# A change to a kernel

A Trainium2 kernel in raw Bass for eight cores. Each change is traced through the code before it is run; then its result is given, and at the end why.

## The inputs

From the reference program:

~~~python
D_MODEL = 1024
BATCH = 8
SEQ = 2048
DEPTH = 1
DA_HEADS = 4
DA_HEAD_DIM = 64
DA_V_DIM = 2 * DA_HEAD_DIM
RET_HEADS = 4
RET_QK_DIM = 64
RET_V_DIM = 128
RET_CHUNK = 128
Q_BLOCK = 128
D_FF = 2816
ROPE_THETA = 10000.0
EPS = 1e-6
N_MOD = 9
DA_QK_W = DA_HEADS * 2 * DA_HEAD_DIM
DA_V_W = DA_HEADS * DA_V_DIM
RET_QK_W = RET_HEADS * RET_QK_DIM
RET_V_W = RET_HEADS * RET_V_DIM
IN_SPLITS = (DA_QK_W, DA_QK_W, DA_V_W, RET_QK_W, RET_QK_W, RET_V_W, RET_V_W, D_MODEL, D_MODEL)
IN_WIDTH = 2 * DA_QK_W + DA_V_W + 2 * RET_QK_W + 2 * RET_V_W + 2 * D_MODEL
def setup_inputs(seed: int = 0) -> dict:
    key = jax.random.key(seed)
    ks = jax.random.split(key, 32)
    f32 = jnp.float32
    L = DEPTH
    D = D_MODEL
    def nrm(k, shape, scale):
        return jax.random.normal(k, shape, f32) * scale
    def gain(k, shape):
        return 1.0 + 0.05 * jax.random.normal(k, shape, f32)
    base_logit = jnp.log(2.0 ** (5.0 + jnp.arange(RET_HEADS, dtype=f32)) - 1.0)
    offset = jax.random.randint(ks[2], (BATCH, 1), 0, 1024, dtype=jnp.int32)
    positions = jnp.arange(SEQ, dtype=jnp.int32)[None, :] + offset
    return {
        'x': nrm(ks[0], (BATCH, SEQ, D), 1.0),
        'c': nrm(ks[1], (BATCH, D), 1.0),
        'positions': positions,
        'w_ada': nrm(ks[3], (L, D, N_MOD * D), D ** -0.5),
        'b_ada': nrm(ks[4], (L, N_MOD * D), 0.02),
        'norm_ffn1': gain(ks[5], (L, D)),
        'ffn1_w1': nrm(ks[6], (L, D, D_FF), D ** -0.5),
        'ffn1_w3': nrm(ks[7], (L, D, D_FF), D ** -0.5),
        'ffn1_w2': nrm(ks[8], (L, D_FF, D), D_FF ** -0.5),
        'norm_mix': gain(ks[9], (L, D)),
        'w_in': nrm(ks[10], (L, D, IN_WIDTH), D ** -0.5),
        'b_merge': nrm(ks[11], (L, 2, D), 0.02),
        'da_q_gain': gain(ks[12], (L, DA_HEAD_DIM)),
        'da_k_gain': gain(ks[13], (L, DA_HEAD_DIM)),
        'da_lambda_q1': nrm(ks[14], (L, DA_HEAD_DIM), 0.1),
        'da_lambda_k1': nrm(ks[15], (L, DA_HEAD_DIM), 0.1),
        'da_lambda_q2': nrm(ks[16], (L, DA_HEAD_DIM), 0.1),
        'da_lambda_k2': nrm(ks[17], (L, DA_HEAD_DIM), 0.1),
        'da_subln': gain(ks[18], (L, DA_V_DIM)),
        'ret_decay_f': base_logit[None] + nrm(ks[19], (L, RET_HEADS), 0.1),
        'ret_decay_b': base_logit[None] + nrm(ks[20], (L, RET_HEADS), 0.1),
        'ret_norm': gain(ks[21], (L, RET_V_DIM)),
        'w_branch_a': nrm(ks[22], (L, DA_V_W, D), DA_V_W ** -0.5),
        'w_branch_r': nrm(ks[23], (L, RET_V_W, D), RET_V_W ** -0.5),
        'w_out': nrm(ks[24], (L, D, D), D ** -0.5),
        'norm_ffn2': gain(ks[25], (L, D)),
        'ffn2_w1': nrm(ks[26], (L, D, D_FF), D ** -0.5),
        'ffn2_w3': nrm(ks[27], (L, D, D_FF), D ** -0.5),
        'ffn2_w2': nrm(ks[28], (L, D_FF, D), D_FF ** -0.5),
    }
~~~

## The kernel

This version passes the check below. Parts that the changes do not touch are left out, as marked.

~~~python
import math
import numpy as np
import concourse.bass as bass
import concourse.mybir as mybir
from concourse.bass_utils import run_bass_kernel_spmd
F32 = mybir.dt.float32
BF16 = mybir.dt.bfloat16
I32 = mybir.dt.int32
AF = mybir.ActivationFunctionType
ALU = mybir.AluOpType
AX = mybir.AxisListType
D = 1024
S = 2048
NB = 8
DFF = 2816
NCH = D // 128
NFC = DFF // 128
NT = S // 128
# ... lines 19 to 26 left out
class Sig:
    def __init__(self, nc, name, table):
        self.sem = nc.alloc_semaphore(name)
# ... lines 30 to 32 left out
    def up(self, key=None, by=1):
        self.n += by
        self.now[key] = self.n
        return by
    def at(self, key):
        return 1 if self.known is None else self.known[key]
def write_program(nc, table):
    sigs = {}
    def sig(name):
        sigs[name] = Sig(nc, name, table)
        return sigs[name]
# ... lines 44 to 69 left out
    def view(off, dtype, shape, parts=128):
        n = math.prod(shape)
        es = DSIZE[dtype]
        assert off % 4 == 0 and off + n * es <= 207 * 1024, (off, shape)
        ap = arena.bitcast(dtype)[0:parts, off // es: off // es + n]
        if len(shape) == 2:
            ap = ap.rearrange("p (a b) -> p a b", a=shape[0])
        elif len(shape) == 3:
            ap = ap.rearrange("p (a b c) -> p a b c", a=shape[0], b=shape[1])
        elif len(shape) == 4:
            ap = ap.rearrange("p (a b c d) -> p a b c d", a=shape[0], b=shape[1], c=shape[2])
        return ap
# ... lines 82 to 88 left out
    K = 1024
    OFF_CONST = 64 * K
    OFF_FREE = 70 * K
    XT = view(0, F32, [NCH, S])
    at = [OFF_CONST]
# ... lines 94 to 97 left out
    ONESF = const(F32, [128]); IDB = const(BF16, [128])
# ... lines 99 to 110 left out
    ADP += [view(OFF_FREE + 84 * K + i * 4 * K, F32, [1024]) for i in range(5)]
    ACCA = [view(OFF_FREE + 122 * K + i * 4 * K, F32, [1024]) for i in range(2)]
    ADS = [view(OFF_FREE + 126 * K + i * 4 * K, F32, [1024]) for i in range(2)]
    HTG = view(OFF_FREE, BF16, [NCH, 1024])
    GT = view(OFF_FREE + 16 * K, BF16, [NFC, 1024])
    W1s = [view(OFF_FREE + 60 * K + i * 8 * K, BF16, [NCH, 256]) for i in range(3)]
    W3s = [view(OFF_FREE + 60 * K + i * 8 * K + 4 * K, BF16, [NCH, 256]) for i in range(3)]
    W2s = [view(OFF_FREE + 84 * K + i * 11 * K, BF16, [NFC, 256]) for i in range(2)]
    O_SCR = OFF_FREE + 106 * K
    SL = [view(O_SCR + i * 2 * K, F32, [512]) for i in range(2)]
    FSQ = [view(O_SCR + 4 * K + i * 2 * K, F32, [512]) for i in range(2)]
    FRS = [view(O_SCR + 8 * K + i * 2 * K, F32, [512]) for i in range(2)]
    FTM = [view(O_SCR + 12 * K + i * 2 * K, F32, [512]) for i in range(2)]
    FSQM = [view(OFF_FREE + 132 * K + i * 2 * K, F32, [512]) for i in range(2)]
    FSTM = view(OFF_FREE + 106 * K, F32, [512])
    FTMM = [view(OFF_FREE + 110 * K + i * 2 * K, F32, [512]) for i in range(2)]
    LQK = view(OFF_FREE + 134 * K, F32, [256]); PRD = view(OFF_FREE + 135 * K, F32, [128])
    POSI = view(OFF_FREE + 126 * K, I32, [512]); POSF = view(OFF_FREE + 122 * K, F32, [512])
    KI = view(OFF_FREE + 126 * K, I32, [512]); WM = view(OFF_FREE + 126 * K, F32, [512])
    KF = view(OFF_FREE + 128 * K, F32, [512])
    COSC = [view(OFF_FREE + o * K, F32, [512]) for o in (124, 120)]
    SINC = [view(OFF_FREE + o * K, F32, [512]) for o in (130, 108)]
    HTH = [view(OFF_FREE + i * 16 * K, BF16, [NCH, 1024]) for i in range(2)]
# ... lines 134 to 140 stand in the diff
    ZSb = [view(OFF_FREE + (122 + i * 2) * K, F32, [512]) for i in range(2)]
    ZRb = [view(OFF_FREE + (126 + i * 2) * K, F32, [512]) for i in range(2)]
    ZCb = [view(OFF_FREE + (130 + i * 2) * K, F32, [512]) for i in range(2)]
    ZNb = view(OFF_FREE + 134 * K, BF16, [2, 512])
    ZDb = [view(OFF_FREE + (49 + i * 2) * K, F32, [512]) for i in range(2)]
    O_EP = OFF_FREE + 110 * K
    ACS = view(O_EP, F32, [8, 129])
    T1e = view(O_EP + 4 * K + 256, F32, [4, 128]); Oe = view(O_EP + 6 * K + 256, F32, [4, 128])
    ONe = view(O_EP + 8 * K + 256, BF16, [4, 128])
    RC = view(O_EP + 9 * K + 256, F32, [4, 2]); RL = view(O_EP + 9 * K + 288, F32, [4])
    RSE = view(O_EP + 9 * K + 320, F32, [4])
    RQT = view(OFF_FREE + 100 * K, BF16, [2, S]); RKT = view(OFF_FREE + 108 * K, BF16, [2, S])
    YT = view(OFF_FREE + 100 * K, BF16, [4, S])
    VR = view(OFF_FREE + 32 * K, BF16, [NT, 512]); SG = view(OFF_FREE + 116 * K, BF16, [NT, 512])
    RB = view(OFF_FREE + 60 * K, BF16, [NT, 4, 128])
    MK = view(OFF_FREE + 48 * K, F32, [2, 2, 128]); XI = view(OFF_FREE + 50 * K, F32, [2, 2, 128])
    ST = [view(OFF_FREE + (52 + 2 * i) * K, F32, [4, 128]) for i in range(2)]
    JR = view(OFF_FREE + 52 * K, F32, [4, 128]); YG = view(OFF_FREE + 54 * K, BF16, [2, 4, 128])
    KZ = view(OFF_FREE + 132 * K, BF16, [2, 8, 64]); PR = view(OFF_FREE + 132 * K, BF16, [2, 2, 256])
    QX = [view(OFF_FREE + (56 + 2 * i) * K, BF16, [2, 2, 2, 128]) for i in range(2)]
    MG = [view(OFF_FREE + o * K, BF16, [S]) for o in (32, 36, 40, 44, 48, 124, 128, 132)]
    O_MW = [OFF_FREE + o * K for o in (76, 60)]
    MWA = [view(o, BF16, [NCH, 128]) for o in O_MW]
    MWR = [view(o + 2 * K, BF16, [NCH, 128]) for o in O_MW]
    MBA = [view(o + 4 * K, BF16, [4, 128]) for o in O_MW]
    MBR = [view(o + 5 * K, BF16, [4, 128]) for o in O_MW]
    SA = [view(OFF_FREE + (116 + i * 2) * K, F32, [512]) for i in range(2)]
    SR = [view(OFF_FREE + (120 + i * 2) * K, F32, [512]) for i in range(2)]
    WO = [view(OFF_FREE + o * K, BF16, [NCH, 256]) for o in (52, 56, 66, 70)]
    def ht(k, g):
        return HTH[g // 2][:, k, (g % 2) * 512:(g % 2 + 1) * 512]
    def ht_tile(k, tt):
        return HTH[tt // 8][:, k, (tt % 8) * 128:(tt % 8 + 1) * 128]
    CON, CONB, CON2 = sig('const_loaded'), sig('constb_loaded'), sig('const2_loaded')
    WAL = [[sig('wada_loaded%d_%d' % (g, k)) for k in range(NCH)] for g in range(2)]
    WSTL = [sig('wada_staged%d' % i) for i in range(2)]
    XL = [[sig('x_loaded%d_%d' % (h, c)) for c in range(NCH)] for h in range(2)]
# ... lines 178 to 184 stand in the diff
    SIC, ADA, EPC, MODS = sig('silu_c'), sig('ada_mm'), sig('eps_set'), sig('mod_step')
    ADV = sig('ada_scaled')
    FAD = sig('ffn_norm_add')
    NSQ, NSS = sig('norm_square'), sig('norm_sum')
    NLN, NRS, NMU, HTD = sig('norm_ln'), sig('norm_rs'), sig('norm_mult'), sig('norm_ht')
    NMUP = sig('norm_mult_pool')
    UPA, UPB, SIL, GLU, DWN, RES = (sig('up_a'), sig('up_b'), sig('silu'), sig('glu'), sig('down'), sig('residual'))
    LAMD, LAMA, ROD, ROA = sig('lam_dve'), sig('lam_act'), sig('rope_dve'), sig('rope_act')
    ZMM, ZSQ, ZSS, ZLN, ZRS, ZQN, ZCP = (sig('z_mm'), sig('z_square'), sig('z_sum'), sig('z_ln'), sig('z_rs'),
                                        sig('z_normed'), sig('z_copied'))
    ZRO, ZT1, ZT2, ZQK = sig('z_rot'), sig('z_cos'), sig('z_sin'), sig('z_done')
    ZT1P = sig('z_cos_pool')
    MSD = sig('qz_va_set')
    VMM, VCA, VCD, GCA = sig('v_mm'), sig('v_copied_act'), sig('v_copied_dve'), sig('gate_silu')
    SMM, EXP, PVM = sig('score_mm'), sig('exp'), sig('pv_mm')
    ACD, EPD, EPA = sig('acc_copied'), sig('epi_dve'), sig('epi_act')
    OTP, OCD = sig('o_transposed'), sig('o_copied')
    RSD, RSA = sig('ret_setup_dve'), sig('ret_setup_act')
    RTK, RKZ, RKV, RSC, RRB = (sig('ret_kt'), sig('ret_kz'), sig('ret_kv'), sig('ret_state'), sig('ret_state_bf'))
    RSM, RMK, RQX, RPV = sig('ret_score'), sig('ret_masked'), sig('ret_qx'), sig('ret_pv')
    RQZ = sig('ret_qx_zero')
    RSQ, RRD, RLN, RRS = sig('ret_square'), sig('ret_reduce'), sig('ret_ln'), sig('ret_rs')
    RYG, RTR, RYT = sig('ret_gated'), sig('ret_transposed'), sig('ret_done')
    MGA, MGB, MGC, MGD = sig('mg_a'), sig('mg_b'), sig('mg_ga'), sig('mg_gr')
    MSA, MSR, MM1, MM2, MMG = sig('mg_sa'), sig('mg_sr'), sig('mg_m1'), sig('mg_m2'), sig('merged')
    WOM = sig('wout_mm')
# ... lines 211 to 234 left out
    def sp_ada(sp):
        for i in range(2 * NCH, 9 * NCH):
# ... lines 237 to 239 left out
            elif i == 2 * NCH:
# ... lines 241 to 274 left out
    def pe_ada(pe, g):
        pe.wait_ge(ADV.sem, ADV.at((g, NCH - 1)))
        acc = ACCA[g] if g < 2 else ACCA[0]
        for j in range(8):
            mm = pe.matmul(ada_ps(g)[:, j:j + 1], lhsT=acc[:, j * 128:(j + 1) * 128], rhs=ONESF[:, 0:1],
                           start=True, stop=True)
        mm.then_inc(ADA.sem, ADA.up(g))
# ... lines 282 to 301 left out
    ADA_TERM = {place: (2 + i // NCH, i % NCH) for i, place in enumerate(ADA_PLACES)}
# ... lines 303 to 325 left out
    def act_square(act, n, g, c):
        x_ready(act, n, g, c)
        if c:
# ... lines 329 to 332 left out
            elif early(n, g):
                if c >= 2:
                    act.wait_ge(FAD.sem, FAD.at((n, g, c - 1)))
            elif c >= 3:
                act.wait_ge(FAD.sem, FAD.at((n, g, c - 2)))
            elif g % 2:
                act.wait_ge(FAD.sem, FAD.at((n, g - 1, NCH - 1)))
            elif n == 1:
# ... lines 341 to 349 left out
    def pe_square_sum(pe, n, g):
# ... lines 351 to 353 left out
        elif g % 2 and not late(n, g) and not early(n, g):
# ... lines 355 to 394 left out
    def pool_ffn(pool, n):
        i = n // 2
        for tg in range(2):
            for j in range(11):
# ... lines 399 to 401 left out
                elif tg:
                    pool.wait_ge(UPB.sem, UPB.at((n, 0, (9 + j if j < 2 else 8) * 2 + 1, 1)))
                elif n:
# ... lines 405 to 408 left out
                elif j == 1:
# ... lines 410 to 413 left out
            for j in range(4):
# ... lines 415 to 417 left out
                elif tg:
                    pool.wait_ge(DWN.sem, DWN.at((n, 0, (j + 2) * 2 + 1, 1)))
                elif n == 0:
# ... lines 421 to 424 left out
    def pe_ffn(pe, n):
# ... lines 426 to 431 left out
        for tg in range(2):
            for m in range(2 * NFC):
# ... lines 434 to 442 left out
                elif tg:
                    pe.wait_ge(GLU.sem, GLU.at((n, 0, NFC - 1, half)))
                elif n and m == 0:
                    pe.wait_ge(RES.sem, RES.at((1, NCH - 1, 2)))
                for k in range(NCH):
                    if m < 2:
                        pe.wait_ge(HTD.sem, HTD.at(((n, tg * 2 + half), k)))
                    mm = pe.matmul(ps(2 * q), lhsT=W1s[sl][:, k, fl * 128:(fl + 1) * 128],
                                   rhs=HTG[:, k, half * 512:(half + 1) * 512], start=(k == 0), stop=(k == NCH - 1))
                mm.then_inc(UPA.sem, UPA.up((n, tg, f, half)))
                if n and tg == 0 and m == 0:
                    pe.wait_ge(RES.sem, RES.at((1, NCH - 1, 3)))
                for k in range(NCH):
                    mm = pe.matmul(ps(2 * q + 1), lhsT=W3s[sl][:, k, fl * 128:(fl + 1) * 128],
                                   rhs=HTG[:, k, half * 512:(half + 1) * 512], start=(k == 0), stop=(k == NCH - 1))
                mm.then_inc(UPB.sem, UPB.up((n, tg, f, half)))
            if tg == 0:
                pe_square_sum(pe, n, 2)
            elif n == 0:
                pe_square_sum(pe, 1, 0)
            for d in range(NCH):
# ... lines 464 to 468 left out
                for half in range(2):
# ... lines 470 to 477 left out
                    for f in range(NFC):
                        mm = pe.matmul(ps(4 + half), lhsT=W2s[j % 2][:, f, dl * 128:(dl + 1) * 128],
                                       rhs=GT[:, f, half * 512:(half + 1) * 512], start=(f == 0), stop=(f == NFC - 1))
                    mm.then_inc(DWN.sem, DWN.up((n, tg, d, half)))
                    if n == 0 and tg and d == 0 and half == 0:
                        pe_square_sum(pe, 1, 1)
    def act_ffn(act, n):
# ... lines 485 to 495 left out
        for tg in range(2):
            for m in range(2 * NFC):
# ... lines 498 to 501 left out
                elif tg:
# ... lines 503 to 516 left out
            elif n == 0:
# ... lines 518 to 528 left out
    def dve_ffn(dve, n):
# ... lines 530 to 540 left out
        for tg in range(2):
# ... lines 542 to 575 left out
            elif n == 0:
# ... lines 577 to 616 left out
    def sp_tables(sp, br):
# ... lines 618 to 621 left out
        for key, dst, src in (('sin', SIN, SINC[br]), ('cos', COS, COSC[br])):
            sp.wait_ge(ROA.sem, ROA.at((br, key)))
# ... lines 624 to 627 left out
    def dve_tables(dve, br, part):
        def step(ins, key):
            ins.then_inc(ROD.sem, ROD.up((br, key)))
            dve.wait_ge(ROD.sem, ROD.at((br, key)))
        ang = COSC[br]
        if part == 0:
            if br == 0:
                dve.wait_ge(POL.sem, POL.at('in'))
                step(dve.tensor_copy(out=POSF, in_=POSI), 'posf')
            else:
                dve.wait_ge(FAD.sem, FAD.at((1, 1, NCH - 1)))
            step(dve.tensor_scalar(out=ang, in0=POSF, scalar1=INV[:, br:br + 1], scalar2=None, op0=ALU.mult), 'ang')
            step(dve.tensor_scalar(out=KI, in0=ang, scalar1=1.0 / TWO_PI, scalar2=None, op0=ALU.mult), 'ki')
            step(dve.tensor_copy(out=KF, in_=KI), 'kf')
            step(dve.scalar_tensor_tensor(out=ang, in0=KF, scalar=-CW1, in1=ang, op0=ALU.mult, op1=ALU.add), 'r1')
            step(dve.scalar_tensor_tensor(out=ang, in0=KF, scalar=-CW2, in1=ang, op0=ALU.mult, op1=ALU.add), 'r2')
            return
        dst, shift, w = ((SINC[br], 0.0, 's'), (COSC[br], math.pi / 2, 'c'))[part - 1]
        step(dve.tensor_scalar(out=dst, in0=ang, scalar1=shift, scalar2=None, op0=ALU.add), w + 'a')
        step(dve.tensor_scalar(out=KF, in0=dst, scalar1=PI_LO, scalar2=None, op0=ALU.is_gt), w + 'g')
        step(dve.tensor_scalar(out=WM, in0=dst, scalar1=-PI_LO, scalar2=None, op0=ALU.is_lt), w + 'l')
        step(dve.scalar_tensor_tensor(out=dst, in0=KF, scalar=-TWO_PI, in1=dst, op0=ALU.mult, op1=ALU.add), w + 'p')
        step(dve.scalar_tensor_tensor(out=dst, in0=WM, scalar=TWO_PI, in1=dst, op0=ALU.mult, op1=ALU.add), w + 'm')
        step(dve.tensor_scalar(out=dst, in0=dst, scalar1=PI_LO, scalar2=-PI_LO, op0=ALU.min, op1=ALU.max), w + 'x')
    def act_tables(act, br):
        act.wait_ge(ROD.sem, ROD.at((br, 'sx')))
        act.activation(out=SINC[br], in_=SINC[br], func=AF.Sin).then_inc(ROA.sem, ROA.up((br, 'sin')))
# ... lines 655 to 678 stand in the diff
        pool.dma_start(out=WS[sl][:, :, 0:w], in_=win_block(c0, w)).then_inc(WSL[sl].sem, WSL[sl].up(load, 16))
    def pair_units(pr):
        return [(load, hl, g) for gh in range(2) for load in (('q', pr), ('k', pr)) for hl in range(2)
                for g in (2 * gh, 2 * gh + 1)]
    ZBANK = (0, 1, 6)
    def pe_qk_product(pe, us, pr, i):
        load, hl, g = us[i]
        sl = SLOT[load]
        if hl == 0 and g == 0:
            pe.wait_ge(WSL[sl].sem, WSL[sl].at(load))
        if load == ('q', 0) and hl == 0:
            pe.wait_ge(HTD.sem, HTD.at(((1, g), NCH - 1)))
        if i >= 3:
            pe.wait_ge(ZQN.sem, ZQN.at(us[i - 3]))
        elif pr and i == 2:
            pe.wait_ge(ACD.sem, ACD.at((0, 1, 3, 2)))
        for k in range(NCH):
            mm = pe.matmul(ps(ZBANK[i % 3]), lhsT=WS[sl][:, k, hl * 128:(hl + 1) * 128], rhs=ht(k, g),
                           start=(k == 0), stop=(k == NCH - 1))
        mm.then_inc(ZMM.sem, ZMM.up(us[i]))
    def pe_qk(pe, pr):
        us = pair_units(pr)
# ... lines 701 to 720 left out
    def act_qk(act, pr):
# ... lines 722 to 724 left out
        for i in range(len(us) + 1):
            if i < len(us):
                act.wait_ge(ZMM.sem, ZMM.at(us[i]))
# ... lines 728 to 745 left out
    def dve_qk(dve, pr):
# ... lines 747 to 749 left out
        for i in range(len(us) + 1):
# ... lines 751 to 753 left out
                dve.wait_ge(ZRS.sem, ZRS.at(us[i]))
                gain = 0 if us[i][0][0] == 'q' else 1
                dve.scalar_tensor_tensor(out=ZNb[:, i % 2, :], in0=ps(ZBANK[i % 3]), scalar=GQK[:, gain:gain + 1],
                                         in1=ZRb[i % 2], op0=ALU.mult, op1=ALU.mult).then_inc(ZQN.sem, ZQN.up(us[i]))
            if i >= 1:
                u, b = us[i - 1], (i - 1) % 2
                load, hl, g = u
                dve.wait_ge(ZRO.sem, ZRO.at(u))
                dve.tensor_tensor(out=ZDb[b], in0=ps(4 + b), in1=SIN[:, tok(g)], op=ALU.mult).then_inc(
                    ZT2.sem, ZT2.up(u))
                dve.wait_ge(ZT1P.sem, ZT1P.at(u))
                dve.wait_ge(ZT2.sem, ZT2.at(u))
                dst = QT if load[0] == 'q' else KT
                dve.tensor_tensor(out=dst[:, hl, tok(g)], in0=ZCb[b], in1=ZDb[b], op=ALU.add).then_inc(
                    ZQK.sem, ZQK.up(u))
    def pool_qk(pool, pr):
        for i, u in enumerate(pair_units(pr)):
            if pr == 0 and i == 0:
                pool.wait_ge(TBL.sem, TBL.at(0))
            if pr == 0 and i < 8:
                pool_normed(pool, 1, 2 + i // 4, 2 * i % NCH + 1)
            pool.wait_ge(ZQN.sem, ZQN.at(u))
# ... lines 776 to 781 stand in the diff
            if i < len(us):
                load, _, g = us[i]
                sl = SLOT[load]
                if g == 0:
                    pe.wait_ge(WSL[sl].sem, WSL[sl].at(load))
                if i >= 3:
                    pe.wait_ge(ZCP.sem, ZCP.at(us[i - 3]))
                for k in range(NCH):
                    mm = pe.matmul(ps(i % 3), lhsT=WS[sl][:, k, 0:128], rhs=ht(k, g), start=(k == 0),
                                   stop=(k == NCH - 1))
                mm.then_inc(ZMM.sem, ZMM.up(us[i]))
            if i == 3:
                pe_da_out(pe, 1, 1, 3)
            if i >= 1:
                pe.wait_ge(ZCP.sem, ZCP.at(us[i - 1]))
                if i >= 3:
                    pe.wait_ge(ZT2.sem, ZT2.at(us[i - 3]))
                elif i == 2:
# ... lines 800 to 805 stand in the diff
            act.wait_ge(ZMM.sem, ZMM.at(u))
            if i >= 2:
                act.wait_ge(ZQK.sem, ZQK.at(us[i - 2]))
# ... lines 809 to 822 stand in the diff
            load, _, g = u
            dve.wait_ge(ZRO.sem, ZRO.at(u))
            dve.tensor_tensor(out=ZSb[i % 2], in0=ps(3 + i % 2), in1=SIN[:, tok(g)], op=ALU.mult).then_inc(
                ZT2.sem, ZT2.up(u))
            dve.wait_ge(ZT1P.sem, ZT1P.at(u))
            dve.wait_ge(ZT2.sem, ZT2.at(u))
            dst = RQT if load[0] == 'rq' else RKT
            dve.tensor_tensor(out=dst[:, load[1], tok(g)], in0=ZCb[i % 2], in1=ZSb[i % 2], op=ALU.add).then_inc(
                ZQK.sem, ZQK.up(u))
    GATE_TILES = [(('rg', i), tt) for i in range(2) for tt in range(NT)]
    def pe_gate(pe, i):
        load, tt = GATE_TILES[i]
        pe_tokens(pe, load, (tt,))
    def act_gate(act, i):
        load, tt = GATE_TILES[i]
        if i == 0:
            act.wait_ge(ZQK.sem, ZQK.at(RET_UNITS[-1]))
        act.wait_ge(VMM.sem, VMM.at((load, tt)))
        act.activation(out=SG[:, tt, load[1] * 256:(load[1] + 1) * 256], in_=ps(6 + tt % 2, 0, 256),
                       func=AF.Silu).then_inc(GCA.sem, GCA.up((load, tt)))
    def pe_tokens(pe, load, tiles=range(NT)):
        sl = SLOT[load]
        for tt in tiles:
            if tt == 0:
# ... lines 847 to 859 stand in the diff
                mm = pe.matmul(ps(6 + b, 0, 256), lhsT=ht_tile(k, tt), rhs=WS[sl][:, k, 0:256],
                               start=(k == 0), stop=(k == NCH - 1))
            mm.then_inc(VMM.sem, VMM.up((load, tt)))
    def act_tokens(act, load):
        for tt in range(0, NT, 2):
            act.wait_ge(VMM.sem, VMM.at((load, tt)))
            act.copy(out=v_dst(load, tt), in_=v_src(load, 0)).then_inc(VCA.sem, VCA.up((load, tt)))
    def dve_tokens(dve, load):
        for tt in range(1, NT, 2):
            dve.wait_ge(VMM.sem, VMM.at((load, tt)))
            dve.tensor_copy(out=v_dst(load, tt), in_=v_src(load, 1)).then_inc(VCD.sem, VCD.up((load, tt)))
    def v_dst(load, tt):
        return VA[:, tt, :, 0:128] if load[0] == 'v' else VR[:, tt, load[1] * 256:(load[1] + 1) * 256]
    def v_src(load, b):
        src = ps(6 + b, 0, 256)
        return src.rearrange("p (h d) -> p h d", h=2) if load[0] == 'v' else src
    DA_STEPS = [(hl, qg, kt) for hl in range(2) for qg in range(4) for kt in range(NT)]
    DA_RS, DA_OUT = 9, 11
    def pe_da_scores(pe, pr, i):
        hl, qg, kt = DA_STEPS[i]
        if i >= 2:
            pe.wait_ge(EXP.sem, EXP.at((pr,) + DA_STEPS[i - 2]))
        elif i == 0:
            pe.wait_ge(ZQK.sem, ZQK.at((('k', pr), 1, 3)))
        for m in range(2):
            rows = slice(m * 64, (m + 1) * 64)
            mm = pe.matmul(ps(2 * (i % 2) + m), lhsT=KT[rows, hl, chunk(kt)], rhs=QT[rows, hl, tok(qg)],
                           start=True, stop=True)
        mm.then_inc(SMM.sem, SMM.up((pr, hl, qg, kt)))
    def pe_da_pv(pe, pr, i):
        hl, qg, kt = DA_STEPS[i]
        pe.wait_ge(EXP.sem, EXP.at((pr, hl, qg, kt)))
        if i == 0:
            pe.wait_ge(VCA.sem, VCA.at((('v', pr), NT - 2)))
            pe.wait_ge(VCD.sem, VCD.at((('v', pr), NT - 1)))
            pe.wait_ge(MSD.sem, MSD.at(('va', pr)))
        for j in range(8):
# ... lines 897 to 900 left out
            mm = pe.matmul(ps(4 + j // 3, c, c + 129), lhsT=PT[:, i % 3, m, chunk(qt)], rhs=VA[:, kt, hl, 0:129],
                           start=(kt == 0 and j % 3 == 0), stop=(kt == NT - 1), skip_group_check=True)
        mm.then_inc(PVM.sem, PVM.up((pr, hl, qg, kt)))
# ... lines 904 to 924 left out
    def act_da(act, pr):
        for i, (hl, qg, kt) in enumerate(DA_STEPS):
# ... lines 927 to 929 left out
            if i >= 3:
                act.wait_ge(PVM.sem, PVM.at((pr,) + DA_STEPS[i - 3]))
            act.activation(out=PT[:, i % 3, :, :], in_=pp[i % 2].rearrange("p (m c) -> p m c", m=2), func=AF.Exp,
                           scale=0.125).then_inc(EXP.sem, EXP.up((pr, hl, qg, kt)))
    def dve_da(dve, pr):
        for hl in range(2):
            for qg in range(4):
                u = (pr, hl, qg)
                def step(ins, key):
                    ins.then_inc(EPD.sem, EPD.up(u + (key,)))
                    dve.wait_ge(EPD.sem, EPD.at(u + (key,)))
                dve.wait_ge(PVM.sem, PVM.at(u + (NT - 1,)))
                for b in range(3):
                    w = 3 if b < 2 else 2
                    dve.tensor_copy(out=ACS[:, 3 * b:3 * b + w, :],
                                    in_=ps(4 + b, 0, w * 129).rearrange("p (a b) -> p a b", a=w)).then_inc(
                        ACD.sem, ACD.up(u + (b,)))
                dve.wait_ge(ACD.sem, ACD.at(u + (2,)))
                acc = ACS.rearrange("p (t m) c -> p t m c", m=2)
                step(dve.reciprocal(out=RC, in_=acc[:, :, :, 128]), 'rc')
                step(dve.tensor_scalar(out=RL, in0=RC[:, :, 1], scalar1=NLAM[:, 0:1], scalar2=None, op0=ALU.mult), 'rl')
                dve.tensor_tensor(out=T1e, in0=acc[:, :, 1, 0:128], in1=RL.unsqueeze(2).to_broadcast([128, 4, 128]),
                                  op=ALU.mult).then_inc(EPD.sem, EPD.up(u + ('t1',)))
                step(dve.tensor_tensor(out=Oe, in0=acc[:, :, 0, 0:128], in1=RC[:, :, 0:1].to_broadcast([128, 4, 128]),
                                       op=ALU.mult), 't0')
                step(dve.tensor_tensor(out=Oe, in0=Oe, in1=T1e, op=ALU.add), 'o')
                step(dve.tensor_tensor(out=T1e, in0=Oe, in1=Oe, op=ALU.mult), 'sq')
                dve.tensor_reduce(out=RSE, in_=T1e, axis=AX.X, op=ALU.add).then_inc(EPD.sem, EPD.up(u + ('ss',)))
                dve.wait_ge(EPA.sem, EPA.at(u + ('rs',)))
                dve.tensor_tensor(out=ONe, in0=Oe, in1=RSE.unsqueeze(2).to_broadcast([128, 4, 128]),
                                  op=ALU.mult).then_inc(EPD.sem, EPD.up(u + ('out',)))
                dve.wait_ge(OTP.sem, OTP.at(u))
                dve.tensor_scalar(out=OAT[:, pr * 2 + hl, tok(qg)], in0=ps_bf4(7), scalar1=GSUB[:, 0:1], scalar2=None,
                                  op0=ALU.mult).then_inc(OCD.sem, OCD.up(u))
    def dve_da_ones(dve, pr):
# ... lines 965 to 971 stand in the diff
            dve.tensor_scalar(out=ST[0][:, (h % 2) * 2 + h // 2, :], in0=ET, scalar1=0.0, scalar2=LGN[:, 4 + h:5 + h], op0=ALU.min,
                              op1=ALU.mult).then_inc(RSD.sem, RSD.up('b'))
        dve.wait_ge(RSD.sem, RSD.at('b'))
        dve.tensor_tensor(out=MK4, in0=MK4, in1=ST[0], op=ALU.add).then_inc(RSD.sem, RSD.up('fb'))
        for di in range(2):
            dve.tensor_scalar(out=ZET[:, di * 4:(di + 1) * 4], in0=LG[:, di * 4:(di + 1) * 4], scalar1=JV[:, di:di + 1],
                              scalar2=None, op0=ALU.mult).then_inc(RSD.sem, RSD.up('zet'))
        dve.wait_ge(RSA.sem, RSA.at('mask'))
        dve.tensor_tensor(out=MK4, in0=MK4, in1=DG.unsqueeze(1).to_broadcast([128, 4, 128]), op=ALU.mult).then_inc(
            RSD.sem, RSD.up('mask'))
    def act_ret_setup(act):
        act.wait_ge(RSD.sem, RSD.at('fb'))
        act.activation(out=MK4, in_=MK4, func=AF.Exp).then_inc(RSA.sem, RSA.up('mask'))
        for pr in range(2):
            for di in range(2):
                act.activation(out=XI[:, pr, di, :], in_=XE[:, di, :], func=AF.Exp,
                               scale=LG[:, 8 + di * 2 + pr:9 + di * 2 + pr]).then_inc(RSA.sem, RSA.up('xi'))
        act.activation(out=GAM, in_=LG[:, 8:12], func=AF.Exp, scale=128.0).then_inc(RSA.sem, RSA.up('gam'))
        act.wait_ge(RSD.sem, RSD.at('zet'))
        act.activation(out=ZET, in_=ZET, func=AF.Exp).then_inc(RSA.sem, RSA.up('zet'))
    NSL = NT - 1
    def pe_rt_kt(pe, sl):
        if sl == 0:
            pe.wait_ge(ZQK.sem, ZQK.at(RET_UNITS[-1]))
        if sl >= 2:
            pe.wait_ge(RKZ.sem, RKZ.at(sl - 2))
        for i, n in enumerate((sl, NT - 1 - sl)):
            for pr in range(2):
                c = (i * 2 + pr) * 128
                tr = pe.transpose(ps_bf4(sl % 2)[:, c:c + 128], RKT[:, pr, chunk(n)], IDB)
        tr.then_inc(RTK.sem, RTK.up(sl))
# ... lines 1003 to 1010 stand in the diff
            for pr in range(2):
                for hh in range(2):
                    c, h = (di * 2 + pr) * 128, pr * 2 + hh
                    mm = pe.matmul(ps(2 + sl % 2, c, c + 128)[hh * 64:(hh + 1) * 64, :],
                                   lhsT=KZ[:, sl % 2, di * 4 + h, :], rhs=VR[:, n, h * 128:(h + 1) * 128],
                                   start=True, stop=True)
        mm.then_inc(RKV.sem, RKV.up(sl))
    def dve_rt_kz(dve, sl):
        dve.wait_ge(RTK.sem, RTK.at(sl))
        if sl == 0:
            dve.wait_ge(RSA.sem, RSA.at('zet'))
        if sl >= 2:
            dve.wait_ge(RKV.sem, RKV.at(sl - 2))
        dve.tensor_tensor(out=KZ[:, sl % 2, :, :], in0=ps_bf4(sl % 2).rearrange("p (a b) -> p a b", a=8),
                          in1=ZET.unsqueeze(2).to_broadcast([128, 8, 64]), op=ALU.mult).then_inc(RKZ.sem, RKZ.up(sl))
    def dve_rt_scan(dve, sl):
        dve.wait_ge(RKV.sem, RKV.at(sl))
        kv = ps(2 + sl % 2).rearrange("p (a b) -> p a b", a=4)
        if sl == 0:
            dve.tensor_copy(out=ST[1], in_=kv).then_inc(RSC.sem, RSC.up(sl))
            return
        dve.wait_ge(RSC.sem, RSC.at(sl - 1))
# ... lines 1033 to 1045 left out
    def pe_rt_scores(pe, n):
        if n >= 2:
            pe.wait_ge(RMK.sem, RMK.at(n - 2))
        elif n == 1:
            pe.wait_ge(RSC.sem, RSC.at(NSL - 1))
        for h in range(4):
            pr, rows = h // 2, slice((h % 2) * 64, (h % 2 + 1) * 64)
            mm = pe.matmul(ps(2 * (n % 2) + h % 2, pr * 128, (pr + 1) * 128), lhsT=RKT[rows, pr, chunk(n)],
                           rhs=RQT[rows, pr, chunk(n)], start=True, stop=True)
        mm.then_inc(RSM.sem, RSM.up(n))
    def rt_y(n):
        return 4 + n % 3
    def pe_rt_pv(pe, n):
# ... lines 1059 to 1062 left out
        if n == 2:
            pe.wait_ge(GCA.sem, GCA.at((('rg', 1), NT - 2)))
        if n >= 3:
            pe.wait_ge(RYG.sem, RYG.at(n - 3))
        for h in range(4):
            pr, hh = h // 2, h % 2
            out = ps(rt_y(n), h * 128, (h + 1) * 128)
            mm = pe.matmul(out, lhsT=PR[:, n % 2, hh, pr * 128:(pr + 1) * 128], rhs=VR[:, n, h * 128:(h + 1) * 128], start=(h == 0), stop=False,
                           skip_group_check=True)
            for di in range(2):
                if n != di * (NT - 1):
                    mm = pe.matmul(out, lhsT=QX[n % 2][:, hh, pr, di, :], rhs=RB[:, n, di * 2 + pr, :], start=False,
                                   stop=(di == 1 or n == NT - 1), skip_group_check=True)
        mm.then_inc(RPV.sem, RPV.up(n))
    def pe_rt_out(pe, n):
        pe.wait_ge(RYG.sem, RYG.at(n))
        if n == 0:
            pe.wait_ge(GCA.sem, GCA.at((('rg', 1), NT - 1)))
        if n >= 1:
            pe.wait_ge(RYT.sem, RYT.at(n - 1))
        for h in range(4):
            tr = pe.transpose(ps_bf4(7)[:, h * 128:(h + 1) * 128], YG[:, n % 2, h, :], IDB)
        tr.then_inc(RTR.sem, RTR.up(n))
    def pe_rt(pe):
        pe_rt_kt(pe, 0)
        pe_gate(pe, 0)
        pe_gate(pe, 1)
        for sl in range(NSL):
            if sl + 1 < NSL:
                pe_rt_kt(pe, sl + 1)
            pe_gate(pe, 2 * sl + 2)
            pe_rt_kv(pe, sl)
            pe_gate(pe, 2 * sl + 3)
        for i in range(NT + 4):
            if i < NT:
                pe_rt_scores(pe, i)
            if 1 <= i <= NT:
                pe_rt_pv(pe, i - 1)
# ... lines 1101 to 1107 stand in the diff
        pool.wait_ge(RSA.sem, RSA.at('xi'))
        pool.wait_ge(ZQK.sem, ZQK.at(RET_UNITS[-1]))
        for n in range(NT):
            if n == 2:
                pool_merge(pool, 0)
            if n >= 2:
                pool.wait_ge(RPV.sem, RPV.at(n - 2))
            for hh in range(2):
                rows = slice(hh * 64, (hh + 1) * 64)
                qx = pool.tensor_tensor(out=QX[n % 2][rows, hh, :, :, :],
                                        in0=RQT[rows, :, chunk(n)].unsqueeze(2).to_broadcast([64, 2, 2, 128]),
                                        in1=XI[rows, :, :, :], op=ALU.mult)
            qx.then_inc(RQX.sem, RQX.up(n))
    def act_rt(act):
        act_gate(act, 0)
        act_gate(act, 1)
        for sl in range(NSL):
            act_gate(act, 2 * sl + 2)
            act_gate(act, 2 * sl + 3)
            act_rt_state(act, sl)
        for i in range(1, NT + 4):
            if i <= NT:
                n = i - 1
# ... lines 1131 to 1150 left out
        for sl in range(NSL):
# ... lines 1152 to 1177 left out
    def pool_merge(pool, d):
        sl = d % 2
        if d >= 2:
            pool.wait_ge(MGD.sem, MGD.at((d - 2, 3)))
        elif d == 0:
            pool.wait_ge(VMM.sem, VMM.at((('rg', 1), NT - 1)))
# ... lines 1184 to 1195 left out
    def pe_merge(pe):
        for d in range(NCH):
            sl = d % 2
            pe.wait_ge(MWL[sl].sem, MWL[sl].at(d))
            for tq in range(4):
                b = tq % 2
                was = merge_before(d, tq)
                if was:
                    pe.wait_ge(MM1.sem, MM1.at(was))
                    pe.wait_ge(MM2.sem, MM2.at(was))
                elif b == 1:
# ... lines 1207 to 1210 left out
                for c in range(4):
                    mm = pe.matmul(ps(b * 4), lhsT=MBA[sl][:, c, :], rhs=OAT[:, c, tok(tq)], start=(c == 0),
                                   stop=(c == 3))
                mm.then_inc(MGA.sem, MGA.up((d, tq)))
                for c in range(4):
                    mm = pe.matmul(ps(b * 4 + 1), lhsT=MBR[sl][:, c, :], rhs=YT[:, c, tok(tq)], start=(c == 0),
                                   stop=(c == 3))
                mm.then_inc(MGB.sem, MGB.up((d, tq)))
                for k in range(NCH):
                    mm = pe.matmul(ps(b * 4 + 2), lhsT=MWA[sl][:, k, :], rhs=ht(k, tq), start=(k == 0),
                                   stop=(k == NCH - 1))
                mm.then_inc(MGC.sem, MGC.up((d, tq)))
                for k in range(NCH):
                    mm = pe.matmul(ps(b * 4 + 3), lhsT=MWR[sl][:, k, :], rhs=ht(k, tq), start=(k == 0),
                                   stop=(k == NCH - 1))
                mm.then_inc(MGD.sem, MGD.up((d, tq)))
    OUT_STEPS = [(d, 2 * th + tl) for th in range(2) for d in range(NCH) for tl in range(2)]
    def pe_out(pe):
        for s, (d, tq) in enumerate(OUT_STEPS):
# ... lines 1230 to 1238 left out
            for k in range(NCH):
                mm = pe.matmul(ps(s % 2), lhsT=WO[j][:, k, dl * 128:(dl + 1) * 128], rhs=MG[k][:, tok(tq)],
                               start=(k == 0), stop=(k == NCH - 1))
            mm.then_inc(WOM.sem, WOM.up((d, tq)))
# ... lines 1243 to 1253 left out
    def dve_out(dve):
        dve.wait_ge(MODS.sem, MODS.at(('hg', 1)))
        for s, (d, tq) in enumerate(OUT_STEPS):
# ... lines 1257 to 1266 left out
    def act_merge(act):
        for d in range(NCH):
            for tq in range(4):
                b = tq % 2
                was = merge_before(d, tq)
                act.wait_ge(MGC.sem, MGC.at((d, tq)))
                if was:
                    act.wait_ge(MMG.sem, MMG.at(was))
# ... lines 1275 to 1279 left out
    def dve_merge(dve):
        for d in range(NCH):
            for tq in range(4):
                b = tq % 2
                was = merge_before(d, tq)
                dve.wait_ge(MGA.sem, MGA.at((d, tq)))
                dve.wait_ge(MSA.sem, MSA.at((d, tq)))
                dve.tensor_tensor(out=SA[b], in0=ps(b * 4), in1=SA[b], op=ALU.mult).then_inc(
                    MM1.sem, MM1.up((d, tq)))
                dve.wait_ge(MGB.sem, MGB.at((d, tq)))
                dve.wait_ge(MSR.sem, MSR.at((d, tq)))
                dve.tensor_tensor(out=SR[b], in0=ps(b * 4 + 1), in1=SR[b], op=ALU.mult).then_inc(
                    MM2.sem, MM2.up((d, tq)))
                dve.wait_ge(MM2.sem, MM2.at((d, tq)))
                dve.tensor_tensor(out=MG[d][:, tok(tq)], in0=SA[b], in1=SR[b], op=ALU.add).then_inc(
                    MMG.sem, MMG.up((d, tq)))
    def sp_out(sp):
        for tg in range(2):
            for d in range(NCH):
                sp.wait_ge(RES.sem, RES.at((2, d, tg * 2 + 1)))
                sp.dma_start(out=o_v[:, d, tg * 1024:(tg + 1) * 1024],
                             in_=XT[:, d, tg * 1024:(tg + 1) * 1024]).then_inc(OST.sem, OST.up((tg, d), 16))
        sp.wait_ge(OST.sem, OST.at((1, NCH - 1)))
    with nc.Block() as block:
        @block.tensor
        def _(pe):
            pe_ffn(pe, 0)
            for pr in range(2):
                pe_qk(pe, pr)
# ... lines 1309 to 1316 stand in the diff
            pe_ffn(pe, 2)
        @block.scalar
        def _(act):
            act_x_loads(act)
            act_prologue(act)
            act_ffn(act, 0)
            for pr in range(2):
                act_qk(act, pr)
                act_tokens(act, ('v', pr))
# ... lines 1326 to 1333 stand in the diff
            act_ffn(act, 2)
        @block.vector
        def _(dve):
            dve.memset(EPSC, EPS).then_inc(EPC.sem, EPC.up('set'))
            dve_ffn(dve, 0)
            for pr in range(2):
                dve_qk(dve, pr)
                dve_da_ones(dve, pr)
                dve_tokens(dve, ('v', pr))
# ... lines 1343 to 1350 stand in the diff
            dve_ffn(dve, 2)
        @block.gpsimd
        def _(pool):
            pool_prologue(pool)
            pool_ffn(pool, 0)
            for load in LOADS[0:3]:
                pool_win(pool, load)
            pool_qk(pool, 0)
            for load in LOADS[3:6]:
# ... lines 1360 to 1370 stand in the diff
            for d in range(2, NCH):
                pool_merge(pool, d)
            pool_ffn(pool, 2)
        @block.sync
        def _(sp):
            sp_prologue(sp)
            sp_ada(sp)
            sp_pos(sp)
            sp_tables(sp, 0)
            sp_tables(sp, 1)
            sp_out(sp)
    return {name: s.now for name, s in sigs.items()}
def build_program():
    table = write_program(bass.Bass("TRN2", target_bir_lowering=False), {})
    nc = bass.Bass("TRN2", target_bir_lowering=False)
    write_program(nc, table)
    return nc
_CACHE = {}
def _consts():
    return {
        "ident": np.eye(128, dtype=np.float32),
        "ones": np.ones((128, 128), dtype=np.float32),
# ... lines 1393 to 1415 left out
def kernel(**inp):
# ... lines 1417 to 1427 left out
    w_in = np.array(inp['w_in'][0], dtype=f32, copy=True)
# ... lines 1429 to 1459 left out
    for b in range(NB):
        m = dict(shared)
# ... lines 1462 to 1468 left out
~~~

## The check

Each version is built for the chip and then run in the instruction-level simulator with its race detector on. The run must end, and the outputs must be finite and agree with the reference within bounds. A version can fail by a data race, a semaphore race, a deadlock, NaN or inf, wrong values, a read of memory that it has not written, or a refusal by the build. The simulator fills memory that was never written with NaN and refuses most reads of bytes that still belong to an earlier tile.

## Change 1, to the kernel above

~~~diff
--- before.py
+++ after.py
@@ -134,7 +134,7 @@
     KT = view(OFF_FREE + 32 * K, BF16, [2, S])
     VA = view(OFF_FREE + 40 * K, BF16, [NT, 2, 130])
     PT = view(OFF_FREE + 48 * K + 512, BF16, [3, 2, 512])
-    WS = [view(OFF_FREE + o * K, BF16, [NCH, 256]) for o in (76, 80, 56)]
+    WS = [view(OFF_FREE + o * K, BF16, [NCH, 256]) for o in (76, 80, 56, 48, 52)]
     COS = view(OFF_FREE + 60 * K, F32, [S]); SIN = view(OFF_FREE + 68 * K, F32, [S])
     OAT = view(OFF_FREE + 84 * K, BF16, [4, S])
     QT = view(OFF_FREE + 100 * K, BF16, [2, S])
@@ -178,7 +178,7 @@
     W13L = [sig('w13_loaded%d' % i) for i in range(3)]
     W2L = [sig('w2_loaded%d' % i) for i in range(2)]
     POL, TBL = sig('pos_loaded'), sig('tables_spread')
-    WSL = [sig('win_loaded%d' % i) for i in range(3)]
+    WSL = [sig('win_loaded%d' % i) for i in range(5)]
     MWL = [sig('mw_loaded%d' % i) for i in range(2)]
     WOL = [sig('wout_loaded%d' % i) for i in range(4)]
     OST = sig('out_stored')
@@ -655,24 +655,26 @@
         act.wait_ge(ROD.sem, ROD.at((br, 'cx')))
         act.activation(out=COSC[br], in_=COSC[br], func=AF.Sin).then_inc(ROA.sem, ROA.up((br, 'cos')))
     LOADS = [('q', 0), ('k', 0), ('v', 0), ('q', 1), ('k', 1), ('v', 1),
-             ('rq', 0), ('rk', 0), ('rq', 1), ('rk', 1), ('rv', 0), ('rv', 1), ('rg', 0), ('rg', 1)]
+             ('rq', 0), ('rk', 0), ('rq', 1), ('rk', 1), ('rg', 0), ('rg', 1), ('rv', 0), ('rv', 1)]
     COL = {'q': (0, 256), 'k': (512, 256), 'v': (1024, 256), 'rq': (1536, 128), 'rk': (1792, 128),
            'rv': (2048, 256), 'rg': (2560, 256)}
-    SLOT = {load: i % 3 for i, load in enumerate(LOADS)}
+    SLOT = dict(zip(LOADS, (0, 1, 2, 0, 1, 2, 0, 1, 2, 0, 1, 0, 3, 4)))
+    WAS_THERE = {load: was for i, load in enumerate(LOADS) for was in LOADS[:i] if SLOT[was] == SLOT[load]}
     CHUNKS = {load: (2 if load[0] in 'qk' else 1) for load in LOADS if load[0][-1] in 'qk'}
     def last_mm(load):
         if load in CHUNKS:
             return ZMM, (load, CHUNKS[load] - 1, 3)
         return VMM, (load, NT - 1)
     def pool_win(pool, load):
-        i = LOADS.index(load)
         sl = SLOT[load]
         c0, w = COL[load[0]]
         c0 += load[1] * w
-        if i >= 3:
-            mm, key = last_mm(LOADS[i - 3])
+        if load in WAS_THERE:
+            mm, key = last_mm(WAS_THERE[load])
             pool.wait_ge(mm.sem, mm.at(key))
-        elif i < 2:
+        elif load[0] == 'rv':
+            pool.wait_ge(PVM.sem, PVM.at((1, 1, 3, NT - 1)))
+        elif sl < 2:
             pool.wait_ge(UPB.sem, UPB.at((0, 1, NFC - 1, 1)))
         else:
             pool.wait_ge(DWN.sem, DWN.at((0, 1, NCH - 1, 1)))
@@ -776,6 +778,9 @@
             pool.tensor_tensor(out=ZCb[i % 2], in0=ZNb[:, i % 2, :], in1=COS[:, tok(u[2])], op=ALU.mult).then_inc(
                 ZT1P.sem, ZT1P.up(u))
     RET_UNITS = [((z, pr), 0, g) for pr in range(2) for z in ('rq', 'rk') for g in range(4)]
+    RV_TILES = [(('rv', i), tt) for i in range(2) for tt in range(NT)]
+    def rv_tiles(i):
+        return RV_TILES[(i - 4) * 32 // 12:(i - 3) * 32 // 12] if 4 <= i < 16 else []
     def pe_rqk(pe):
         us = RET_UNITS
         for i in range(len(us) + 1):
@@ -800,6 +805,8 @@
                     pe.wait_ge(ACD.sem, ACD.at((1, 1, 3, 0)))
                 pe.matmul(ps(3 + (i - 1) % 2), lhsT=RMB, rhs=ZNb[:, (i - 1) % 2, :], start=True, stop=True).then_inc(
                     ZRO.sem, ZRO.up(us[i - 1]))
+            for load, tt in rv_tiles(i):
+                pe_tokens(pe, load, (tt,))
     def act_rqk(act):
         us = RET_UNITS
         for i, u in enumerate(us):
@@ -809,14 +816,17 @@
             act.copy(out=ZNb[:, i % 2, :], in_=ps(i % 3)).then_inc(ZCP.sem, ZCP.up(u))
             if i == 1:
                 act_da_rs(act, 1, 1, 3)
+            for load, tt in rv_tiles(i):
+                act.wait_ge(VMM.sem, VMM.at((load, tt)))
+                act.copy(out=v_dst(load, tt), in_=v_src(load, tt % 2)).then_inc(VCA.sem, VCA.up((load, tt)))
     def pool_rqk(pool):
         pool.wait_ge(TBL.sem, TBL.at(1))
         for i, u in enumerate(RET_UNITS):
             pool.wait_ge(ZCP.sem, ZCP.at(u))
             pool.tensor_tensor(out=ZCb[i % 2], in0=ZNb[:, i % 2, :], in1=COS[:, tok(u[2])], op=ALU.mult).then_inc(
                 ZT1P.sem, ZT1P.up(u))
-            if u[2] == 3:
-                pool_win(pool, LOADS[LOADS.index(u[0]) + 3])
+            if i in (3, 7, 15):
+                pool_win(pool, {3: ('rk', 1), 7: ('rg', 0), 15: ('rg', 1)}[i])
     def dve_rqk(dve):
         dve.wait_ge(TBL.sem, TBL.at(1))
         for i, u in enumerate(RET_UNITS):
@@ -847,13 +857,12 @@
                 pe.wait_ge(WSL[sl].sem, WSL[sl].at(load))
             b = tt % 2
             if tt >= 2:
-                cp = GCA if load[0] == 'rg' else (VCA if b == 0 else VCD)
+                cp = GCA if load[0] == 'rg' else VCA if b == 0 or load[0] == 'rv' else VCD
                 pe.wait_ge(cp.sem, cp.at((load, tt - 2)))
             elif load == ('rg', 1):
                 pe.wait_ge(GCA.sem, GCA.at((('rg', 0), NT - 2 + b)))
             elif load == ('rg', 0) or load == ('rv', 1):
-                cp = VCA if b == 0 else VCD
-                pe.wait_ge(cp.sem, cp.at((('rv', 1 if load[0] == 'rg' else 0), NT - 2 + b)))
+                pe.wait_ge(VCA.sem, VCA.at((('rv', 1 if load[0] == 'rg' else 0), NT - 2 + b)))
             elif load != ('v', 0):
                 pe.wait_ge(OCD.sem, OCD.at((0 if load == ('v', 1) else 1, 1, 3)))
             for k in range(NCH):
@@ -965,7 +974,7 @@
         dve.memset(VA[:, :, :, 128:130], 1.0).then_inc(MSD.sem, MSD.up(('va', pr)))
     MK4 = MK.rearrange("p a b c -> p (a b) c")
     def dve_ret_setup(dve):
-        dve.wait_ge(PVM.sem, PVM.at((1, 1, 3, NT - 1)))
+        dve.wait_ge(VMM.sem, VMM.at((('rv', 1), NT - 1)))
         for h in range(4):
             dve.tensor_scalar(out=MK[:, h % 2, h // 2, :], in0=ET, scalar1=0.0, scalar2=LG[:, h:h + 1], op0=ALU.max,
                               op1=ALU.mult).then_inc(RSD.sem, RSD.up('f'))
@@ -1003,8 +1012,7 @@
     def pe_rt_kv(pe, sl):
         pe.wait_ge(RKZ.sem, RKZ.at(sl))
         if sl == 0:
-            pe.wait_ge(VCA.sem, VCA.at((('rv', 1), NT - 2)))
-            pe.wait_ge(VCD.sem, VCD.at((('rv', 1), NT - 1)))
+            pe.wait_ge(VCA.sem, VCA.at((('rv', 1), NT - 1)))
         if sl >= 2:
             pe.wait_ge(RSC.sem, RSC.at(sl - 2))
         for di, n in enumerate((sl, NT - 1 - sl)):
@@ -1101,7 +1109,8 @@
             if i >= 4:
                 pe_rt_out(pe, i - 4)
     def pool_rt(pool):
-        pool.wait_ge(VMM.sem, VMM.at((('rv', 1), NT - 1)))
+        pool.wait_ge(ZMM.sem, ZMM.at((('rq', 1), 0, 3)))
+        pool.wait_ge(ZT1P.sem, ZT1P.at(RET_UNITS[-1]))
         for i in range(2):
             for hh in range(2):
                 pool.memset(QX[i][(1 - hh) * 64:(2 - hh) * 64, hh, :, :, :], 0.0).then_inc(RQZ.sem, RQZ.up('zero'))
@@ -1309,8 +1318,6 @@
                 pe_tokens(pe, ('v', pr))
                 pe_da(pe, pr)
             pe_rqk(pe)
-            for load in LOADS[10:12]:
-                pe_tokens(pe, load)
             pe_rt(pe)
             pe_merge(pe)
             pe_out(pe)
@@ -1326,8 +1333,6 @@
                 act_da(act, pr)
             act_rqk(act)
             act_ret_setup(act)
-            for load in LOADS[10:12]:
-                act_tokens(act, load)
             act_rt(act)
             act_merge(act)
             act_out(act)
@@ -1343,8 +1348,6 @@
                 dve_da(dve, pr)
             dve_rqk(dve)
             dve_ret_setup(dve)
-            for load in LOADS[10:12]:
-                dve_tokens(dve, load)
             dve_rt(dve)
             dve_merge(dve)
             dve_out(dve)
@@ -1360,11 +1363,9 @@
                 pool_win(pool, load)
             pool_qk(pool, 1)
             pool_win(pool, ('rq', 0))
-            for load in LOADS[7:9]:
+            for load in (('rk', 0), ('rq', 1), ('rv', 0), ('rv', 1)):
                 pool_win(pool, load)
             pool_rqk(pool)
-            for load in LOADS[13:]:
-                pool_win(pool, load)
             pool_rt(pool)
             pool_merge(pool, 1)
             pool_wout(pool)
~~~

### Trace

1. The hunks in order.
 - `WS` gains slots at 48 K and 52 K. `WSL` grows to five semaphores.
 - `LOADS` puts rg before rv, `SLOT` becomes explicit, `WAS_THERE` names the previous tenant, and `pool_win` gets a PVM wait for rv.
 - `RV_TILES`/`rv_tiles` are new. `pe_rqk` and `act_rqk` carry the rv tiles on banks 6 and 7, and `act` now makes every rv copy into `VR`.
 - `pool_rqk` issues rk1, rg0 and rg1 at i = 3, 7 and 15.
 - `pe_tokens` and `pe_rt_kv` wait on VCA instead of VCD for rv.
 - `dve_ret_setup` waits VMM of (rv1, 15). `pool_rt` waits ZMM of rq1 and the last ZT1P.
 - The old rv loops are removed from PE, ACT and DVE. The pool load order changes.

2. Slots. Zipping gives q0:0, k0:1, v0:2, q1:0, k1:1, v1:2, rq0:0, rk0:1, rq1:2, rk1:0, rg0:1, rg1:0, rv0:3, rv1:4. The comprehension overwrites, so the latest earlier tenant stays: rq0←q1, rk0←k1, rq1←v1, rk1←rq0, rg0←rk0, rg1←rk1. `last_mm` gives ZMM with key `(load, 0, 3)` for rq/rk, since `'rq' in 'qk'` is false, and `pe_rqk` produces that key. For v1 it gives VMM (v1, 15). rv0 and rv1 have no tenant and take the PVM branch, while q0, k0 and v0 still reach their old branches.

3. Does any DMA share a slot semaphore while another is in flight? Each reload waits for a matmul that itself came after the earlier load's WSL wait. `WSL[3]` and `WSL[4]` carry one load each. The warning in the Trainium skill's DMA page about two DMAs in flight on one semaphore is not met.

4. Bytes of the new slots. A slot is 8·256·2 = 4096 bytes, so they are 48–52 K and 52–56 K.
 - `PT` spans 48.5 K to 54.5 K, `ZDb` 49–53 K, and `VA` is 16·2·130·2 = 8320 bytes, ending at 48 K + 128.
 - The load waits `PVM.at((1, 1, 3, NT - 1))`, the last PV matmul, which is the last reader of `PT` and `VA`.
 - Their writers were waited on by PE through EXP, VCA, VCD and MSD.
 - `ZDb` is read by DVE before ZQK of (k, 1), 1, 3, which `pe_da_scores` waits on at i = 0. `dve_rqk` uses `ZSb`, not `ZDb`. The slots are free.

5. What takes those bytes next? `MK` is 48–50 K, `XI` 50–52 K, `ST` 52–56 K, `YG` 54–56 K. `dve_ret_setup` begins at `VMM.at((('rv', 1), NT - 1))`, after the last rv matmul. Matmuls complete in program order (the Trainium skill's TensorE page), so rv0's reads are covered too. ACT writes `XI` only after RSD 'fb'. `ST[0]` is written in `dve_ret_setup` after its VMM wait; `ST[1]` and `YG` follow later. Ordered.

6. `QX` covers 56–60 K, slot 2, whose last tenant is now rq1. `pool_rt` waits ZMM (rq1, 0, 3) before the memsets, and that matmul had waited for its load. rv1 stops at 56 K. The old VMM wait protected rv1 in slot 2, where it no longer lives. The ZT1P wait is on an increment Pool issued earlier, so it cannot block for ever.

7. rv tile counts: i = 4 gives tiles 0:2, i = 5 gives 2:5, i = 6 gives 5:8, i = 10 gives 16:18, i = 15 gives 29:32. All 32 appear once, in the same order on PE and ACT.

8. Can PE and ACT lock? At i = 5 PE issues the product us[5] and the rotation us[4], then tiles 2, 3, 4. Tile 2 waits VCA tile 0, made by ACT in its i = 4. Tile 4 waits VCA tile 2, made in ACT's i = 5. ACT there needs ZMM us[5] and ZQK us[3]; the latter needs ZRO us[3], issued by PE at i = 4. Both precede PE's tiles of i = 5. At i = 10 tiles 16 and 17 wait VCA (rv0, 14) and (rv0, 15), copied by ACT in i = 9. At i = 15 tile 31 waits tile 29, which ACT copies in i = 15 after ZMM us[15] and ZQK us[13]. Each ZCP that PE needs for the next rotation comes before the rv copies in ACT's iteration. No cycle there.

9. First trip, i = 4: tiles 0 and 1 of rv0 wait `OCD` of (1, 1, 3). That needs OTP from `pe_da_out(pe, 1, 1, 3)`, issued at i = 3, and the `rs` step ACT issues at i = 1. Both lie earlier in queue order. The same wait covers bank 7's transpose readout and bank 6's ACS copy, which is earlier on DVE. rqk uses banks 0–2 and 3–4, disjoint from 6 and 7. Tiles alternate b = tt % 2 and each reuse waits for the copy two tiles back, so ACT never reads a bank PE is writing.

10. Pool stalls at rv0 until attention ends. Does attention need Pool? The printed `pe_da_scores`, `act_da` and `dve_da` wait on nothing from Pool after `pool_qk(1)`. rq0, rk0 and rq1 are issued before the stall. rk1 at i = 3 waits ZMM us[3]; PE needs it at us[12]. rg0 at 7 and rg1 at 15 wait ZMM us[7] and us[15], which PE reaches without them. rg1 is consumed by the gates after `pe_rqk`.

11. `VR` is 32–48 K, over `KT` (32–40 K) and `VA`. ACT now writes it during rqk, behind VMM of an rv tile, hence after every score and PV matmul. Nothing printed in rqk touches those bytes otherwise; `RQT` and `RKT` start at 100 K.

12. Readers of `VR`: `pe_rt_kv` at sl = 0 waits `VCA.at((('rv', 1), NT - 1))`. ACT's queue is FIFO and all 32 copies are ACT's, so this covers them. `pe_rt_pv` is later on PE. `v_src(load, tt % 2)` matches the PE bank, and `act.copy` from PSUM to bf16 in SBUF is legal.

13. Gates: rg0's first two tiles wait VCA (rv1, 14) and (rv1, 15), keys that now exist. rg1 waits GCA of rg0. VCD is no longer raised for rv; every printed wait for it has gone, and left-out lines cannot be judged. `pool_merge(0)` writes 76–82 K after VMM (rg1, 15), covering slots 0 and 1 though rg0 and rg1 swapped slots.

14. Tail chain: DVE finishes rqk, waits VMM (rv1, 15), reaches 'fb' and 'zet', and then waits RSA 'mask'. ACT, done with rqk, needs only 'fb' and 'zet', issued before that wait. Pool then gets 'xi'. No cycle.

15. No failing access was found. The riskiest new one is the rv DMA into 48–56 K over `PT`, `VA`'s tail and `ZDb`, closed by the PVM wait, with reuse closed by the VMM wait in `dve_ret_setup`. The PE–ACT interleave closes by the hand run in step 8. The forecast is a pass, with the left-out lines as the remaining risk.

Verdict before the run: it passes the check (chance of passing: 91 in 100).

### Result

The version passed the check.

## Why change 1 passed

A near version failed with a data race:

~~~text
RaceCondition: Serialization hazard (Pool instruction with Q7 core 4 writing SBUF partitions 64-79 then Pool instruction with Q7 core 0 writing SBUF partitions 64-79): the earlier instruction is Pool instruction #151 and engine Pool is only synchronized with Pool instructions through #149 when the current instruction issues; two Q7 cores both reading, or both writing, the same 16 SBUF partitions at the same time can corrupt data and hang the Pool engine (seen on trn2 hardware). Make the Pool engine wait for the earlier instruction's completion before it issues the current one.
Earlier instruction:
[cut]
~~~

From that version to this one:

~~~diff
--- before.py
+++ after.py
@@ -1111,4 +1111,5 @@
     def pool_rt(pool):
         pool.wait_ge(ZMM.sem, ZMM.at((('rq', 1), 0, 3)))
+        pool.wait_ge(ZT1P.sem, ZT1P.at(RET_UNITS[-1]))
         for i in range(2):
             for hh in range(2):
~~~

The weakest place is the head of `pool_rt`. The last compute instruction of `pool_rqk` (only the start of the rg1 load follows it) writes `ZCb` from partition 0, so core 4 writes 64-79. The first memset takes `QX[i][(1 - hh) * 64:(2 - hh) * 64, ...]` with hh = 0, from partition 64, so core 0 writes 64-79. The buffers differ; only cores and partitions collide.

In the kernel before the change the VMM wait on `('rv', 1), NT - 1` covered this indirectly: PE's late rv tiles waited VCD, and DVE made those copies after `dve_rqk`, hence after `dve.wait_ge(ZT1P.sem, ZT1P.at(u))` for the last unit. The change moves every rv copy to ACT and drops the VMM wait, so the chain is gone; the ZMM wait on `rq` 1 does not restore it.

The near version lacked the ZT1P wait. Its message names Pool instruction #151, with Pool synchronized only through #149. Likely #151 is unit 15 and #149 unit 13: unit 15's `ZCP` comes after ACT's wait on `ZQK.at(us[i - 2])`. `pool.wait_ge(ZT1P.sem, ZT1P.at(RET_UNITS[-1]))` closes the gap. The rule on one core per 16 partitions is the message's; the Trainium skill's GPSIMD page adds that consecutive Pool instructions are no barrier between cores. Nothing here was run on a chip.

The trace in hindsight. The forecast was right. Steps 4 to 9 decided it, and their recounts hold: `PT` ends at 54.5 K, tiles 0:2 through 29:32, and ACT's i = 5 copy feeding tile 4. The gap is step 6: it considered the ZT1P wait only for blocking ("so it cannot block for ever") and credited the old VMM wait only with protecting rv1, not with ordering Pool against its own earlier write. Step 15 therefore named the DMA over `PT` as riskiest. The pass settles, in the simulator, the PE-ACT interleave and the slot reuse. Step 13 left open the waits in left-out lines, and step 10 spoke for the printed attention code only.

To carry over. When a change moves copies to another engine or drops a wait, check whether that path also ordered one Pool instruction's completion before the next Pool instruction whose start partition maps the same 16 partitions to a different Q7 core.
